# A change to a kernel

A Trainium2 kernel in raw Bass. Each change is traced through the code before it is run; then its result is given, and at the end why.

## The inputs

From the reference program:

~~~python
D_MODEL = 1024
BATCH = 1
SEQ = 256
DEPTH = 2
CHUNK = 64
N_MIXERS = 2
N_HEADS = 16
HEAD_DIM = D_MODEL // N_HEADS
IDX_HEADS = 8
IDX_DIM = 64
TOPK_MAX = 256
Q_BLOCK = 128
ATTN_SPLITS = (D_MODEL, 2 * D_MODEL, 3 * D_MODEL,
               3 * D_MODEL + IDX_HEADS * IDX_DIM,
               3 * D_MODEL + IDX_HEADS * IDX_DIM + IDX_DIM)
ATTN_PROJ = 3 * D_MODEL + IDX_HEADS * IDX_DIM + IDX_DIM + IDX_HEADS
SSM_WIDTH = D_MODEL
SSM_GROUP = 16
SSM_GROUPS = SSM_WIDTH // SSM_GROUP
SSM_STATE = 64
SSM_GROUP_BLOCK = 16
D_FF = 2816
CONV_WIDTH = 3
EPS = 1e-6
kernel_name = 'hybrid_dsa_s5_convffn_adaln'
_drawn_inputs = setup_inputs
def setup_inputs(seed: int = 0) -> dict:
    key = jax.random.key(seed)
    ks = jax.random.split(key, 24)
    f32 = jnp.float32
    n_attn = (DEPTH + 1) // 2
    n_ssm = DEPTH // 2
    G, P, GS = SSM_GROUPS, SSM_STATE, SSM_GROUP
    def nrm(k, shape, std):
        return std * jax.random.normal(k, shape, f32)
    lam_im_base = math.pi * jnp.arange(P, dtype=f32)
    return {
        'x': nrm(ks[0], (BATCH, SEQ, D_MODEL), 1.0),
        'c': nrm(ks[1], (BATCH, D_MODEL), 1.0),
        'mod_w': nrm(ks[2], (DEPTH, D_MODEL, 6 * D_MODEL), 0.5 * D_MODEL ** -0.5),
        'mod_b': nrm(ks[3], (DEPTH, 6 * D_MODEL), 0.02),
        'norm_mix_g': 1.0 + nrm(ks[4], (DEPTH, D_MODEL), 0.02),
        'norm_ffn_g': 1.0 + nrm(ks[5], (DEPTH, D_MODEL), 0.02),
        'attn_w_in': nrm(ks[6], (n_attn, D_MODEL, ATTN_PROJ), D_MODEL ** -0.5),
        'attn_w_out': nrm(ks[7], (n_attn, D_MODEL, D_MODEL), D_MODEL ** -0.5),
        'ssm_w_in': nrm(ks[8], (n_ssm, D_MODEL, SSM_WIDTH), D_MODEL ** -0.5),
        'ssm_lam_re': -0.5 + nrm(ks[9], (n_ssm, G, P), 0.01),
        'ssm_lam_im': lam_im_base + nrm(ks[10], (n_ssm, G, P), 0.01),
        'ssm_log_dt': jax.random.uniform(ks[11], (n_ssm, G), f32,
                                         minval=math.log(1e-3), maxval=math.log(1e-1)),
        'ssm_b_re': nrm(ks[12], (n_ssm, G, P, GS), (2.0 * GS) ** -0.5),
        'ssm_b_im': nrm(ks[13], (n_ssm, G, P, GS), (2.0 * GS) ** -0.5),
        'ssm_c_re': nrm(ks[14], (n_ssm, G, GS, P), 0.5),
        'ssm_c_im': nrm(ks[15], (n_ssm, G, GS, P), 0.5),
        'ssm_d': nrm(ks[16], (n_ssm, G, GS), 1.0),
        'ssm_w_glu': nrm(ks[17], (n_ssm, SSM_WIDTH, 2 * D_MODEL), SSM_WIDTH ** -0.5),
        'ffn_w_up': nrm(ks[18], (DEPTH, D_MODEL, 2 * D_FF), D_MODEL ** -0.5),
        'ffn_conv_w': nrm(ks[19], (DEPTH, CONV_WIDTH, 2 * D_FF), CONV_WIDTH ** -0.5),
        'ffn_conv_b': nrm(ks[20], (DEPTH, 2 * D_FF), 0.02),
        'ffn_w_down': nrm(ks[21], (DEPTH, D_FF, D_MODEL), D_FF ** -0.5),
        'final_g': 1.0 + nrm(ks[22], (D_MODEL,), 0.02),
    }
def setup_inputs(seed=0):
    import zlib
    import numpy as np
    out = dict(_drawn_inputs(seed))
    spreads = {}
    factors = {'norm_mix_g': 2.717,
     'norm_ffn_g': 6.643,
     'ssm_lam_re': 200.0,
     'ffn_conv_b': 7.192,
     'final_g': 24.568,
     'ssm_lam_im': 64.0,
     'ssm_log_dt': 64.0,
     'ssm_b_re': 64.0,
     'ssm_b_im': 64.0,
     'ssm_c_re': 64.0,
     'ssm_c_im': 64.0}
    for name, (base, spread) in spreads.items():
        noise = np.random.default_rng([zlib.crc32(name.encode()), seed]).standard_normal(out[name].shape)
        drawn = base * np.exp(spread * noise) if base else spread * noise
        out[name] = __import__('jax').numpy.asarray(drawn.astype(out[name].dtype))
    for name, factor in factors.items():
        out[name] = (out[name] * factor).astype(out[name].dtype)
    return out
~~~

## The kernel

This version passes the check below. Parts that the changes do not touch are left out, as marked.

~~~python
from contextlib import ExitStack
import numpy as np
import concourse.bass as bass
from concourse import mybir
from concourse.bass import ds
F32 = mybir.dt.float32
F32R = mybir.dt.float32r
ALU = mybir.AluOpType
ACT = mybir.ActivationFunctionType
AX = mybir.AxisListType
P = 128
D = 1024
KT = D // P
T = 256
HEADS, HD = 16, 64
PAIRS = HEADS // 2
IH = 8
KEEP = T // 4
FF = 2816
FT = FF // P
EPS = 1e-6
RAW, SPL = 6, 3
N_IN = 30
# ... lines 24 to 30 left out
W_SIN = W_FFN0 + N_FFN
# ... lines 32 to 34 left out
S_KI, S_WI, S_QI, S_Q, S_K, S_V = 0, 1, 2, 6, 14, 22
CH = 6 * D // 512
MS = 4
C_PROJ, C_ATT, C_FFN = 4, 6, 14
LCH = 4
NJ = T // LCH
PR = 32
TWO_PI = 6.283185307179586
# ... lines 43 to 48 left out
PRM = ["lr", "li", "ldt", "dt", "th", "mag", "sin", "cos", "are", "aim", "cre", "cim", "rho", "frac",
       "t0", "t1", "t2", "t3"]
PRM_IN = 3
def build(nc, t):
    with ExitStack() as ctx:
        def sb(name, shape, dt=F32):
            return ctx.enter_context(nc.sbuf_tensor(name, shape, dt))
        def sem(name):
            return ctx.enter_context(nc.semaphore(name))
        x = sb("x", [P, KT, T])
        hh = sb("hh", [P, KT, T], F32R)
        hl = sb("hl", [P, KT, T], F32R)
        raw = sb("raw", [P, RAW, 1024])
        whi = sb("whi", [P, SPL, 1024], F32R)
        wlo = sb("wlo", [P, SPL, 1024], F32R)
# ... lines 64 to 70 left out
        ident = sb("ident", [P, P])
        ones = sb("ones", [P, P])
        craw = sb("craw", [P, KT])
        cond = sb("cond", [P, KT, 3])
        picks = sb("picks", [P, 2])
        prm = sb("prm", [P, len(PRM), PR])
        conv = sb("conv", [P, 2, 4, 2 * FT])
        modc = sb("modc", [P, 2 * 48])
        modb = sb("modb", [P, 2 * 48])
        gains = sb("gains", [P, 5, KT])
        amul = sb("amul", [P, 4, KT])
# ... lines 82 to 84 left out
        jrow = sb("jrow", [P, NJ])
        slope = sb("slope", [P, HEADS])
        epsc = sb("epsc", [P, 1])
        idle = sb("idle", [P, 1])
        zrow = sb("zrow", [1, 512], mybir.dt.bfloat16)
        tmp = tmp8[:].rearrange("p (k t) -> p k t", k=KT)
# ... lines 91 to 95 left out
        qkv = carve(cur, N_IN * T).rearrange("p (n t) -> p n t", n=N_IN)
# ... lines 97 to 115 left out
        tab = carve(cur, 4096)
# ... lines 117 to 132 left out
        u = ffn[:].rearrange("p (m j l) -> p m j l", m=KT, l=LCH)
        cb = ffn[:, 0:1024].rearrange("p (a e t) -> p a e t", a=2, e=2)
        sg = ffn[:, 1024:1536].rearrange("p (a t) -> p a t", a=2)
        ab = ffn[:, 1536:2048].rearrange("p (a t) -> p a t", a=2)
        mslot = ([mraw[:, s, :] for s in range(MS)],
# ... lines 138 to 143 stand in the diff
            return prm[:, PRM.index(name), :]
        acc = ctx.enter_context(nc.psum_tensor("acc", [P, 4, 512], F32))
        up = ctx.enter_context(nc.psum_tensor("up", [P, 2, 512], F32))
        gv = ctx.enter_context(nc.psum_tensor("gv", [P, 512], F32))
        misc = ctx.enter_context(nc.psum_tensor("misc", [P, 512], F32))
        diag_ready, rstd_ready = sem("diag_ready"), sem("rstd_ready")
        fold_done = sem("fold_done")
        cond_in = sem("cond_in")
        prm_in = sem("prm_in")
        early_in = sem("early_in")
        small_in = sem("small_in")
        m_early = [sem(f"m_early{j}") for j in range(3 * MS)]
        sum_row, csum = sem("sum_row"), sem("csum")
        x_in = sem("x_in")
        w_loaded = [sem(f"w_loaded{j}") for j in range(RAW)]
# ... lines 159 to 164 stand in the diff
        mod_col = sem("mod_col")
        amul_ready = sem("amul_ready")
        set_up = sem("set_up")
        cond_ready = sem("cond_ready")
        prm_v, prm_a = sem("prm_v"), sem("prm_a")
        x_upd = sem("x_upd")
        sq_ready, ssum, rt_ready, ri_norm, hp_ready = (
            sem("sq_ready"), sem("ssum"), sem("rt_ready"), sem("ri_norm"), sem("hp_ready"))
        act_hi, act_lo = sem("act_hi"), sem("act_lo")
        qkv_ready = sem("qkv_ready")
# ... lines 175 to 188 left out
        st_done, st_ready = sem("st_done"), sem("st_ready")
        tab_arg, tab_ready = sem("tab_arg"), sem("tab_ready")
        u_ready = sem("u_ready")
        v_done, v_read, g_ready, g2_ready, rot_s, h_ready = (
            sem("v_done"), sem("v_read"), sem("g_ready"), sem("g2_ready"), sem("rot_s"), sem("h_ready"))
# ... lines 194 to 201 stand in the diff
            def load_w(n, i=0, free=True):
                if free:
                    sp_.wait_ge(lo_ready, n + RAW * i - RAW + 1)
                sp_.dma_start(raw[:, n % RAW, :], t["w"][n + RAW * i, :, :]).then_inc(w_loaded[n % RAW], 16)
            def load_m(c, i=0):
                for s in range(MS):
# ... lines 208 to 226 stand in the diff
            with sp_.Fori(0, 4) as i:
                for n in range(RAW, 2 * RAW):
                    load_w(n, i)
            for n in range(W_OUT, W_OUT + RAW):
                load_w(n)
            def load_att(c, i=0):
                for s in range(MS):
                    sp_.wait_ge(mod_used, (c - 2 + 2 * i) * MS + s + 1)
                    sp_.dma_start(mslot[c % 2][s], t["mw"][(c + 2 * i) * MS + s, :, :]).then_inc((m_loaded, m_odd)[c % 2][s], 16)
            with sp_.Fori(0, 3) as i:
# ... lines 237 to 249 left out
            first = W_SIN + 3
# ... lines 251 to 261 left out
        def _(pe):
            def three(out, n, cols, xh, xl, first, last, skip=False):
                w_h, w_l = whi[:, n % SPL, cols:cols + P], wlo[:, n % SPL, cols:cols + P]
# ... lines 265 to 267 left out
            def project(out, n, i=0, phase=None):
                pe.wait_ge(lo_ready, n + RAW * i + 1)
                for k in range(KT):
                    if phase is not None:
                        pe.wait_ge(act_lo, KT * phase + k + 1)
                    mm = three(out, n, k * P, hh[:, k, :], hl[:, k, :], k == 0, k == KT - 1)
                mm.then_inc(slot_used, 1)
            def gemv(c, i=0, slots=range(MS)):
# ... lines 276 to 278 left out
                for s in slots:
# ... lines 280 to 292 left out
                    for kk in range(2):
                        k = 2 * s + kk
                        j = k % 4
                        mm = pe.matmul(gv[32 * j:32 * j + 2, :], cond[:, k, 1 - odd:3 - odd],
# ... lines 297 to 299 left out
            def columns(pair, i=0):
                pe.wait_ge(gm_ready, pair + i + 1)
                if pair:
                    pe.wait_ge(mod_col, pair + i)
                for q in range(4):
                    mm = pe.matmul(misc[:, 2 * q:2 * q + 2], gm[:, q * P:(q + 1) * P], picks[:], start=True, stop=True)
                mm.then_inc(cols_done, 1)
            def open_bank(bank):
                pe.matmul(bank, zrow[:, 0:P], zrow[:], start=True, stop=True, skip_group_check=True)
            def part(out, n, tiles, phase):
                pe.wait_ge(lo_ready, n + 1)
                for k in tiles:
                    pe.wait_ge(act_lo, KT * phase + k + 1)
                    mm = three(out, n, k * P, hh[:, k, :], hl[:, k, :], k == 0, k == KT - 1, skip=True)
                    if k == KT - 1:
                        mm.then_inc(slot_used, 1)
            def project_two(outs, n, phase, opened=False, tiles=range(KT)):
                pe.wait_ge(lo_ready, n + 2)
                for k in tiles:
                    pe.wait_ge(act_lo, KT * phase + k + 1)
                    for j in range(2):
                        mm = three(outs[j], n + j, k * P, hh[:, k, :], hl[:, k, :], k == 0 and not opened,
                                   k == KT - 1, skip=True)
# ... lines 323 to 336 stand in the diff
                if meanwhile:
                    meanwhile()
                if n:
                    spread_root(n, spread)
            def spread_root(n, spread):
                for h in range(2):
# ... lines 343 to 366 stand in the diff
            pe.wait_ge(qkv_ready, RAW)
            for qt in range(2):
                mm = pe.transpose(misc[:, qt * P:(qt + 1) * P], qkv[:, S_WI, qt * P:(qt + 1) * P], ident[:])
            mm.then_inc(idx_done, 1)
            for step, (qt, keys) in enumerate(((1, T), (0, P))):
# ... lines 372 to 374 left out
                for h in range(IH):
                    r = HD * (h % 2)
                    mm = pe.matmul(acc[:, h % 4, (h // 4) * T:(h // 4) * T + keys],
                                   qkv[r:r + HD, S_QI + h // 2, qt * P:(qt + 1) * P], qkv[r:r + HD, S_KI, 0:keys],
                                   start=True, stop=True)
                mm.then_inc(idx_done, 1)
            pe.wait_ge(wit_ready, 1)
            columns(C_PROJ // 2)
            with pe.Fori(1, N_IN // RAW) as i:
                for n in range(RAW):
                    pe.wait_ge(qkv_ready, n - 1 + RAW * i)
# ... lines 386 to 388 left out
            def scores(p, a):
# ... lines 390 to 398 left out
                for kt in range(2):
                    mm = pe.transpose(acc[:, 2 * a + kt, 384:512], stage[:, a, 2, kt * P:(kt + 1) * P], ident[:])
                mm.then_inc(s_done, 1)
            def turn(p, a):
                pe.wait_ge(p_ready, 4 * (p + 1))
                pe.wait_ge(act_lo, KT + p)
                for e in range(2):
                    for b, src in ((0, T), (1, 0), (2, P)):
                        mm = pe.transpose(up[:, e, b * P:(b + 1) * P], sp[:, a, e, src:src + P], ident[:])
                mm.then_inc(tr_done, 1)
            def values(p, a):
                pe.wait_ge(tr_out, p + 1)
                pe.wait_ge(v_ready, p + 1)
                for e in range(2):
# ... lines 413 to 416 left out
                    mm = pe.matmul(up[rows, 1, 384:512], v1, pt[:, a, e, 2 * P:3 * P], start=False, stop=True)
# ... lines 418 to 461 left out
            def ffn_phase(layer, base, phase):
# ... lines 463 to 465 left out
                def down_step(par, n, i, s, last=False):
                    pe.wait_ge(lo_ready, n + RAW * i + 1)
                    pe.wait_ge(a_lo, FT * layer + s + 1)
                    for m in range(KT):
                        mm = three(acc[:, m // 2, (m % 2) * T:(m % 2 + 1) * T], n, m * P, ah[:, par, :], al[:, par, :],
# ... lines 471 to 498 left out
            def lag_kernels(mts):
                for mt in mts:
                    for q in range(4):
                        pair = mt * 4 + q
                        for r in range(2):
                            mm = pe.matmul(up[32 * q:32 * q + 32, mt // 4, (mt % 4) * P:(mt % 4 + 1) * P],
# ... lines 505 to 511 left out
            def transpose_b(mt):
# ... lines 513 to 515 left out
                for r, bank in ((0, gv), (1, misc)):
                    for q in range(4):
                        mm = pe.transpose(bank[:, q * P:(q + 1) * P], bpow_r[:, r, (4 * mt + q) * P:(4 * mt + q + 1) * P],
                                          ident[:])
                mm.then_inc(bt_done, 1)
            def stack_u(mt):
                pe.wait_ge(u_ready, mt + 1)
                for q in range(4):
                    for l in range(LCH):
                        mm = pe.matmul(acc[32 * l:32 * l + 32, mt % 2, T + q * NJ:T + (q + 1) * NJ],
                                       ident[:, 32 * q:32 * q + 32], u[:, mt, :, l], start=True, stop=True)
                mm.then_inc(st_done, 1)
            def inject(mt):
# ... lines 529 to 533 left out
                for r in range(2):
                    for q in range(4):
                        c = (4 * mt + q) * P
                        mm = pe.matmul(acc[:, 2 + mt % 2, (2 * q + r) * NJ:(2 * q + r + 1) * NJ],
# ... lines 538 to 548 left out
            def emit(mt):
# ... lines 550 to 553 left out
                for l in range(LCH):
                    for r in range(2):
                        for q in range(4):
                            pair = mt * 4 + q
                            mm = pe.matmul(y[32 * q:32 * q + 32, :, l], cpow[:, (l + 1) % 4, r, pair * 32:pair * 32 + 32],
                                           hst[:, r, q, :], start=False, stop=(l == LCH - 1 and r == 1),
                                           skip_group_check=True)
# ... lines 561 to 582 left out
            for m in range(KT):
                for g in range(2):
                    if m >= 2:
                        pe.wait_ge(glu_s, m - 1)
                    if m == 0 and g == 0:
                        part(acc[:, 2, 0:T], W_GLU + 2, range(2), 4)
                        project_two((acc[:, 0, 0:T], acc[:, 1, 0:T]), W_GLU, 4, tiles=range(KT - 1, KT))
                    elif m == 1 and g == 0:
                        part(acc[:, 2, 0:T], W_GLU + 2, range(2, KT), 4)
                    elif m > 0:
                        project(acc[:, 2 * (m % 2) + g, 0:T], W_GLU + 2 * m + g)
            pe.wait_ge(set_up, 5)
            norm(3, CH, misc[:, T:2 * T])
            ffn_phase(1, W_FFN1, 5)
            norm(4, CH, misc[:, T:2 * T])
        @block.scalar
        def _(act):
            def split_hi(n, i=0, ring=True):
                act.wait_ge(w_loaded[n % RAW], 16 * (n // RAW + 1 + i))
                if ring:
                    act.wait_ge(slot_used, n + RAW * i - SPL + 1)
                act.activation(whi[:, n % SPL, :], raw[:, n % RAW, :], ACT.Copy).then_inc(hi_ready, 1)
            def row_out(pair, i=0):
                act.wait_ge(mod_used, 2 * MS * (pair + i + 1))
                if pair:
                    act.wait_ge(cols_done, pair + i)
                act.activation(gm[:], gv[:], ACT.Copy).then_inc(gm_ready, 1)
            def load_m(c, i=0):
                for s in range(MS):
                    act.dma_start(mslot[c % 2][s], t["mw"][(c + i) * MS + s, :, :]).then_inc((m_loaded, m_odd)[c % 2][s], 16)
            def square(norm, k):
                if norm == 0:
                    if k % 2 == 0:
                        act.wait_ge(x_in, 64)
                else:
                    act.wait_ge(x_upd, KT * (norm - 1) + k + 1)
# ... lines 619 to 625 stand in the diff
            def fetch_root():
                act.activation(idle[:], epsc[:], ACT.Sqrt)
            def norm_hi(norm, phase, sh):
# ... lines 629 to 657 stand in the diff
                    act.wait_ge(mod_used, MS * (C_PROJ + 1))
                    load_m(C_PROJ + 2)
            for step, keys in enumerate((T, P)):
                act.wait_ge(idx_done, step + 2)
                if step:
                    row_out(C_PROJ // 2)
                    load_m(C_PROJ + 3)
# ... lines 665 to 677 stand in the diff
                    act.activation(sp[:, a, e, 0:T], sp[:, a, e, 0:T], ACT.Exp, bias=nmx[:, a, e:e + 1],
                                   accum_out=rs[:, a, e:e + 1]).then_inc(exp_done, 1)
                    act.activation(sp[:, a, e, T:T + P], sp[:, a, e, T:T + P], ACT.Exp,
                                   bias=nmx[:, a, 2 + e:3 + e], accum_out=rs[:, a, 2 + e:3 + e]).then_inc(exp_done, 1)
            def turned_out(p, a):
                act.wait_ge(tr_done, p + 1)
                act.activation(pt[:, a, :, :], up[:, :, 0:384], ACT.Copy).then_inc(tr_out, 1)
                act.wait_ge(pv_done, p + 1)
                act.activation(hh_f[:, ds(p * T, T)].rearrange("p (b t) -> p b t", b=2), up[:, :, 384:512],
                               ACT.Copy).then_inc(act_hi, 1)
            act.activation(idle[:], epsc[:], ACT.Exp)
# ... lines 689 to 712 left out
            def ffn_phase(layer, base):
                def chain_a(par, s, need):
                    act.wait_ge(slot_used, need)
                    for e in range(2):
                        act.activation(cb[:, par, e, :], up[:, par, e * T:(e + 1) * T], ACT.Identity,
                                       scale=conv[:, layer, 2, ds(s + e * FT, 1)],
                                       bias=conv[:, layer, 3, ds(s + e * FT, 1)]).then_inc(tap, 1)
# ... lines 720 to 825 left out
        def _(dve):
            def split_lo(n, i=0):
                dve.wait_ge(hi_ready, n + RAW * i + 1)
                dve.tensor_tensor(wlo[:, n % SPL, :], raw[:, n % RAW, :], whi[:, n % SPL, :].bitcast(F32),
                                  ALU.subtract).then_inc(lo_ready, 1)
            def col_out(pair, i=0):
                dve.wait_ge(cols_done, pair + i + 1)
                dve.tensor_tensor(modc[:, ds(8 * (pair + i), 8)].rearrange("p (e q) -> p q e", e=2),
                                  misc[:, 0:8].rearrange("p (q e) -> p q e", e=2),
                                  modb[:, ds(8 * (pair + i), 8)].rearrange("p (e q) -> p q e", e=2),
                                  ALU.add).then_inc(mod_col, 1)
            def scale_columns(norm, sc):
                dve.wait_ge(mod_col, (sc + 8) // 8)
                dve.scalar_tensor_tensor(amul[:, norm, :], modc[:, sc:sc + KT], 1.0, gains[:, norm, :],
                                         ALU.add, ALU.mult).then_inc(amul_ready, 1)
            def normalise(norm):
                dve.wait_ge(rt_ready, norm + 1)
                dve.reciprocal(rt[:], rt[:]).then_inc(ri_norm, 1)
                dve.wait_ge(ri_norm, norm + 1)
                for h in range(2):
                    dve.tensor_scalar(diag[:, h, :], ident[:], rt[:, h:h + 1], None, ALU.mult).then_inc(diag_ready, 1)
            def scaled(norm, k, spread=misc[:, T:2 * T]):
                dve.scalar_tensor_tensor(tmp[:, k, :], x[:, k, :], amul[:, norm, k:k + 1], spread,
                                         ALU.mult, ALU.mult).then_inc(hp_ready, 1)
            def low_in(k, phase, sh):
                dve.wait_ge(act_hi, KT * phase + k + 1)
# ... lines 852 to 858 stand in the diff
                for k in range(KT):
                    low_in(k, phase, sh)
                    if k + 2 < KT:
                        scaled(norm, k + 2)
                    if k == 3 and third is not None:
                        split_lo(third)
            dve.memset(gv[:], 0.0).then_inc(set_up, 1)
            dve.memset(zrow[:], 0.0).then_inc(set_up, 1)
            dve.memset(cond[:, :, 0], 0.0).then_inc(set_up, 1)
            dve.memset(cond[:, :, 2], 0.0).then_inc(set_up, 1)
# ... lines 869 to 899 left out
            step(dve.tensor_tensor(pr("t0"), pr("t0"), pr("t1"), ALU.add))
            step(dve.reciprocal(pr("t3"), pr("t0")))
            step(dve.tensor_scalar(pr("t2"), pr("are"), -1.0, None, ALU.add))
            step(dve.tensor_tensor(pr("t0"), pr("t2"), pr("lr"), ALU.mult))
            step(dve.tensor_tensor(pr("t1"), pr("aim"), pr("li"), ALU.mult))
            step(dve.tensor_tensor(pr("t0"), pr("t0"), pr("t1"), ALU.add))
            step(dve.tensor_tensor(pr("cre"), pr("t0"), pr("t3"), ALU.mult))
            step(dve.tensor_tensor(pr("t0"), pr("aim"), pr("lr"), ALU.mult))
            step(dve.tensor_tensor(pr("t1"), pr("t2"), pr("li"), ALU.mult))
# ... lines 909 to 931 stand in the diff
            dve.wait_ge(wit_ready, 1)
            for step, (qt, keys, off) in enumerate(((1, T, 0), (0, P, T))):
                dve.wait_ge(idx_relu, step + 1)
                for h in range(IH):
# ... lines 936 to 939 left out
                    else:
                        dve.wait_ge(idx_acc, step * 8 + h)
                        dve.scalar_tensor_tensor(out, r, wit[:, qt, h:h + 1], out, ALU.mult, ALU.add).then_inc(idx_acc, 1)
# ... lines 943 to 947 left out
            def top_k(i, slots):
                for n in slots:
                    if n < 4:
                        dve.wait_ge(sel, 2 + 8 * (i - 1) + 2 * n)
                    split_lo(n + SPL, i)
# ... lines 953 to 958 left out
            with dve.Fori(1, N_IN // RAW - 1) as i:
                top_k(i, range(RAW))
            top_k(N_IN // RAW - 1, range(RAW - 1))
            dve.wait_ge(sel, 34)
# ... lines 963 to 968 stand in the diff
                                             ALU.mult, ALU.add).then_inc(bias_ready, 1)
                dve.wait_ge(s_done, p + 1)
                if not (isinstance(p, int) and p < 2):
                    dve.wait_ge(tr_done, p - 1)
                for e in range(2):
                    dve.wait_ge(bias_ready, 2 * p + e + 1)
                    dve.scalar_tensor_tensor(sp[:, a, e, :], acc[:, 2 * a + e, 0:384], HD ** -0.5, bm[:, a, e, :],
                                             ALU.mult, ALU.add).then_inc(sp_ready, 1)
# ... lines 977 to 979 left out
            def v_out(p, a):
                if not (isinstance(p, int) and p < 2):
                    dve.wait_ge(pv_done, p - 1)
                dve.tensor_copy(vsb[:, a, :, :], acc[:, 2 * a:2 * a + 2, 384:512]).then_inc(v_ready, 1)
# ... lines 984 to 1038 left out
            def ffn_phase(layer, base):
# ... lines 1040 to 1093 left out
                for k in range(KT):
                    if k < KT - 2:
                        dve.wait_ge(fold_done, 3 * layer + k // 2 + 1)
                    else:
                        dve.wait_ge(slot_used, base + N_FFN)
                    residual(acc[:, k // 2, (k % 2) * T:(k % 2 + 1) * T], k, 48 * layer + 40)
            ffn_phase(0, W_FFN0)
            scale_columns(2, 48)
            scale_columns(3, 48 + 32)
            split_lo(W_SIN + 1)
            split_lo(W_SIN + 2)
            normalise(2)
            norm_out(2, 3, 56)
            def lags_out():
                dve.wait_ge(k_done, 1)
                dve.wait_ge(kz, 1)
                for q in (0, 2):
# ... lines 1111 to 1117 stand in the diff
                    dve.wait_ge(g2_ready, 8 * mt)
                pairs = slice(4 * mt, 4 * mt + 4)
                v = acc[:, 2 + mt % 2, :].rearrange("p (q r j) -> p q r j", q=4, r=2)
                shape = [P, 4, 2, NJ]
                dve.tensor_tensor(va, v, tcos_v[:, pairs, :].unsqueeze(2).broadcast_to(shape), ALU.mult).then_inc(v_read, 1)
                dve.tensor_tensor(vb, v, tsin_v[:, pairs, :].unsqueeze(2).broadcast_to(shape), ALU.mult).then_inc(v_read, 1)
                dve.wait_ge(v_read, 2 * mt + 2)
                dve.tensor_tensor(va[:, :, 0, :], va[:, :, 0, :], vb[:, :, 1, :], ALU.add).then_inc(g_ready, 1)
                dve.tensor_tensor(va[:, :, 1, :], va[:, :, 1, :], vb[:, :, 0, :], ALU.subtract).then_inc(g_ready, 1)
# ... lines 1127 to 1129 left out
                for q in range(4):
                    for r in range(2):
                        p_ = 4 * mt + q
                        dve.tensor_tensor_scan(g2[:, r, q, :],
                                               prm[:, PRM.index("rho"), p_:p_ + 1].broadcast_to([P, NJ]),
                                               va[:, q, r, :], 0.0, ALU.mult, ALU.add).then_inc(g2_ready, 1)
# ... lines 1136 to 1169 left out
            for m in range(KT):
# ... lines 1171 to 1175 left out
                dve.scalar_tensor_tensor(x[:, m, :], ab[:, m % 2, :], modc[:, 64 + m:65 + m], x[:, m, :],
                                         ALU.mult, ALU.add).then_inc(x_upd, 1)
# ... lines 1178 to 1184 left out
            for k in range(KT):
                dve.scalar_tensor_tensor(tmp[:, k, :], x[:, k, :], gains[:, 4, k:k + 1], misc[:, T:2 * T],
                                         ALU.mult, ALU.mult).then_inc(fin_ready, 1)
        @block.gpsimd
        def _(pool):
            tabs = [0]
            def tab_step(ins):
                ins.then_inc(tab_arg, 1)
                tabs[0] += 1
                if tabs[0] < TAB_STEPS:
                    pool.wait_ge(tab_arg, tabs[0])
            turns = arena[:, 13 * 1024:15 * 1024]
# ... lines 1197 to 1202 stand in the diff
            tab_step(pool.tensor_tensor(tsin, turns, tsin, ALU.subtract))
            tab_step(pool.tensor_scalar(turns, turns, 0.25, None, ALU.add))
            tab_step(pool.tensor_scalar(tcos, turns, ROUND, -ROUND, ALU.add, ALU.add))
            tab_step(pool.tensor_tensor(tcos, turns, tcos, ALU.subtract))
            for j, s in enumerate((S_Q, S_K, S_V)):
                for a in range(2):
                    pool.wait_ge(qkv_ready, s + a + 1)
                    pool.tensor_copy(stage[:, a, j, :], qkv[:, s + a, :]).then_inc(stage_ready, 1)
            pool.wait_ge(qkv_ready, N_IN)
            with pool.Fori(1, PAIRS // 2) as i:
                for a in range(2):
                    pool.wait_ge(s_done, 2 * i + a - 1)
                    for j, s in enumerate((S_Q, S_K, S_V)):
                        pool.tensor_copy(stage[:, a, j, :], qkv_f[:, ds((s + a + 2 * i) * T, T)]).then_inc(stage_ready, 1)
# ... lines 1217 to 1246 left out
            pool.wait_ge(act_lo, 16)
# ... lines 1248 to 1259 left out
                times(c_at(k + 1), c_at(k), "are", "aim", True)
            assert cnt[0] == PW_K
            pool.wait_ge(mod_used, 2 * CH * MS)
            pool.memset(mraw[:].rearrange("p a b -> p (a b)"), 0.0).then_inc(kz, 1)
            pool.wait_ge(k_done, 1)
# ... lines 1265 to 1271 stand in the diff
                sh4 = [P, 2, 4, NJ]
                pool.tensor_tensor(rot1, g2, tcos_v[:, pairs, :].unsqueeze(1).broadcast_to(sh4), ALU.mult).then_inc(rot_s, 1)
                pool.tensor_tensor(rot2, g2, tsin_v[:, pairs, :].unsqueeze(1).broadcast_to(sh4), ALU.mult).then_inc(rot_s, 1)
                pool.wait_ge(rot_s, 2 * mt + 2)
                if mt:
                    pool.wait_ge(y_done, mt)
                pool.tensor_tensor(hst[:, 0, :, 1:NJ], rot1[:, 0, :, 0:NJ - 1], rot2[:, 1, :, 0:NJ - 1],
                                   ALU.subtract).then_inc(h_ready, 1)
                pool.tensor_tensor(hst[:, 1, :, 1:NJ], rot1[:, 1, :, 0:NJ - 1], rot2[:, 0, :, 0:NJ - 1],
                                   ALU.add).then_inc(h_ready, 1)
# ... lines 1282 to 1284 left out
TAB_STEPS = 6
# ... lines 1286 to 1291 left out
def _ffn_weights(up, down):
    u, d = _weights(up), down.reshape(FT, P, D)
    order = [u[0], u[FT], u[1], u[FT + 1]]
# ... lines 1295 to 1302 left out
def _blocks(a):
# ... lines 1304 to 1307 left out
    return out.reshape(P, 1024)
def layout(i):
    f = np.float32
    w_in = i["attn_w_in"][0]
    qi0 = 3 * D
    ki0 = qi0 + IH * HD
    ki, wi = w_in[:, ki0:ki0 + HD], w_in[:, ki0 + HD:]
    w_first = np.concatenate([ki, ki, wi, np.zeros((D, P - IH), f), w_in[:, qi0:ki0], w_in[:, 0:qi0]], axis=1)
    glu = _weights(i["ssm_w_glu"][0])
    glu = glu.reshape(2, KT, P, D)[::-1].transpose(1, 0, 2, 3).reshape(N_GLU, P, D)
    stream = [*_weights(w_first), *_weights(i["attn_w_out"][0]),
# ... lines 1319 to 1326 stand in the diff
    conv = np.concatenate([i["ffn_conv_w"], i["ffn_conv_b"][:, None]], axis=1)
    slopes = (2.0 ** (-8.0 * np.arange(1, HEADS + 1, dtype=f) / HEADS)).astype(f)
    return {
        "w": np.stack(stream),
        "mw": mw,
        "x": i["x"][0].T.reshape(KT, P, T).transpose(1, 0, 2),
        "cond": _columns(i["c"][0]),
        "modb": _columns(mod_b).reshape(P, 96),
        "ident": np.eye(P, dtype=f),
        "ones": np.ones((P, P), f),
        "picks": np.stack([np.arange(P) % 32 == 0, np.arange(P) % 32 == 1], axis=1).astype(f),
# ... lines 1338 to 1367 left out
~~~

## The check

Each version is built for the chip and then run in the instruction-level simulator with its race detector on. The run must end, and the outputs must be finite and agree with the reference within bounds. A version can fail by a data race, a semaphore race, a deadlock, NaN or inf, wrong values, a read of memory that it has not written, or a refusal by the build. The simulator fills memory that was never written with NaN and refuses most reads of bytes that still belong to an earlier tile. The race detector takes semaphore waits and drains, with what follows from them, as order. Queue order serves between TensorE's matmuls and transposes, except in the row-tile case below; on another engine it does not order a compute instruction's write after an earlier compute instruction's read, whatever the distance. It also counts as data races, when nothing orders them, two engines on one PSUM bank and 32-partition quadrant, reads included; two matmuls from different row tiles of one tiling mode into one bank and quadrant; and two Pool instructions in which different Q7 cores both read or both write the same 16 partitions, the cores being counted from each operand's start partition. A wait on an engine's compute instruction covers its earlier compute instructions. Most reads of SBUF or PSUM bytes last written under another tensor's name are refused, padding included.

## Change 1, to the kernel above

~~~diff
--- before.py
+++ after.py
@@ -138,6 +138,9 @@
                  [tmp8[:, 0:1024], tmp8[:, 1024:2048], ffn[:, 0:1024], ffn[:, 1024:2048]])
         early = arena[:, 0:3 * MS * 1024].rearrange("p (s n) -> p s n", n=1024)
         qkv_f = arena[:, 0:N_IN * T]
+        raw_half = raw[:].rearrange("p s (h c) -> p s h c", h=2)
+        whi_half = whi[:].rearrange("p s (h c) -> p (s h) c", h=2)
+        wlo_half = wlo[:].rearrange("p s (h c) -> p (s h) c", h=2)
         hh_f = hh[:].rearrange("p k t -> p (k t)")
         hl_f = hl[:].rearrange("p k t -> p (k t)")
         def pr(name):
@@ -159,6 +162,9 @@
         m_loaded = [sem(f"m_loaded{j}") for j in range(MS)]
         m_odd = [sem(f"m_odd{j}") for j in range(MS)]
         hi_ready, lo_ready, slot_used = sem("hi_ready"), sem("lo_ready"), sem("slot_used")
+        first_hi, first_lo, first_used = sem("first_hi"), sem("first_lo"), sem("first_used")
+        ones_in = sem("ones_in")
+        w_first = [sem(f"w_first{j}") for j in range(RAW)]
         mod_used = sem("mod_used")
         gm_ready = sem("gm_ready")
         cols_done = sem("cols_done")
@@ -194,8 +200,9 @@
         y_done, yv_ready, yg_ready = sem("y_done"), sem("yv_ready"), sem("yg_ready")
         sig_ready, glu_s = sem("sig_ready"), sem("glu_s")
         fin_ready, out_done = sem("fin_ready"), sem("out_done")
-        N_PRM, N_EARLY, N_SMALL = 2, 6, 4
+        N_PRM, N_ONES, N_EARLY, N_SMALL = 2, 3, 3, 4
         N_SSM = 4
+        idx_bank = [acc[:, 0, 0:T], acc[:, 1, 0:T], acc[:, 2, 0:T], acc[:, 3, 0:T], up[:, 0, 0:T], up[:, 1, 0:T]]
         block = ctx.enter_context(nc.Block())
         @block.sync
         def _(sp_):
@@ -208,19 +215,26 @@
                     if not (isinstance(c, int) and isinstance(i, int) and c + i == 0):
                         sp_.wait_ge(mod_used, (c + i - 1) * MS + s + 1)
                     sp_.dma_start(mraw[:, s, :], t["mw"][(c + i) * MS + s, :, :]).then_inc(m_loaded[s], 16)
-            sp_.dma_start(craw[:], t["cond"]).then_inc(cond_in, 16)
-            for dst, name in ((prm[:, 0:PRM_IN, :], "prm"), (jrow[:], "jrow")):
-                sp_.dma_start(dst, t[name]).then_inc(prm_in, 16)
-            load_m(0)
-            for dst, name in ((modb[:], "modb"), (ones[:], "ones"), (ident[:], "ident"), (gains[:], "gains"),
-                              (epsc[:], "epsc"), (picks[:], "picks")):
-                sp_.dma_start(dst, t[name]).then_inc(early_in, 16)
+            def load_half(n, h):
+                sp_.dma_start(raw_half[:, n, h, :], t["w"][n, :, 512 * h:512 * h + 512]).then_inc(
+                    (w_first, w_loaded)[h][n], 16)
+            def load_early(c):
+                for s in range((c - 1) * MS, c * MS):
+                    sp_.dma_start(early[:, s, :], t["mw"][MS + s, :, :]).then_inc(m_early[s], 16)
             for k in range(0, KT, 2):
                 sp_.dma_start(x[:, k:k + 2, :], t["x"][:, k:k + 2, :]).then_inc(x_in, 16)
-            for s in range(3 * MS):
-                sp_.dma_start(early[:, s, :], t["mw"][MS + s, :, :]).then_inc(m_early[s], 16)
+            load_m(0)
+            for dst, name in ((ones[:], "ones"), (ident[:], "ident"), (epsc[:], "epsc")):
+                sp_.dma_start(dst, t[name]).then_inc(ones_in, 16)
+            load_early(1)
+            for dst, name in ((modb[:], "modb"), (gains[:], "gains"), (picks[:], "picks")):
+                sp_.dma_start(dst, t[name]).then_inc(early_in, 16)
             for n in range(RAW):
-                load_w(n, free=False)
+                load_half(n, 0)
+            load_early(2)
+            load_early(3)
+            for n in range(RAW):
+                load_half(n, 1)
             for dst, name in ((conv[:], "conv"), (dcol[:], "dcol"), (slope[:], "slope"), (ndist, "ndist")):
                 sp_.dma_start(dst, t[name]).then_inc(small_in, 16)
             load_m(4)
@@ -323,14 +337,16 @@
                         if k == KT - 1:
                             mm.then_inc(slot_used, 1)
             def norm(n, pairs, spread, meanwhile=None):
-                pe.wait_ge(gm_ready, pairs)
+                if pairs:
+                    pe.wait_ge(gm_ready, pairs)
                 for k in range(KT):
                     pe.wait_ge(sq_ready, KT * n + k + 1)
                     mm = pe.matmul(gv[32 * (k % 4):32 * (k % 4) + 1, 0:T], ones[:, 0:1], tmp[:, k, :],
                                    start=(k < 4), stop=(k >= 4))
                 mm.then_inc(ssum, 1)
                 pe.wait_ge(sum_row, n + 1)
-                pe.wait_ge(mod_col, pairs)
+                if pairs:
+                    pe.wait_ge(mod_col, pairs)
                 for h in range(2):
                     mm = pe.matmul(misc[:, 8 + h:9 + h], gm[:, h * P:(h + 1) * P], picks[:, 0:1], start=True, stop=True)
                 mm.then_inc(csum, 1)
@@ -343,24 +359,34 @@
                     pe.wait_ge(diag_ready, 2 * n + h + 1)
                     mm = pe.matmul(spread[:, h * P:(h + 1) * P], ones[:], diag[:, h, :], start=True, stop=True)
                 mm.then_inc(rstd_ready, 1)
+            def half(n, h):
+                pe.wait_ge((first_lo, lo_ready)[h], n + 1)
+                for kk in range(4):
+                    k = 4 * h + kk
+                    pe.wait_ge(act_lo, k + 1)
+                    w_h, w_l = whi_half[:, n, kk * P:(kk + 1) * P], wlo_half[:, n, kk * P:(kk + 1) * P]
+                    pe.matmul(idx_bank[n], w_h, hh[:, k, :], start=(k == 0), stop=False, skip_group_check=True)
+                    pe.matmul(idx_bank[n], w_h, hl[:, k, :], start=False, stop=False, skip_group_check=True)
+                    mm = pe.matmul(idx_bank[n], w_l, hh[:, k, :], start=False, stop=(k == KT - 1), skip_group_check=True)
+                mm.then_inc((first_used, slot_used)[h], 1)
             pe.wait_ge(set_up, 4)
+            pe.wait_ge(ones_in, 16 * N_ONES)
+            pe.wait_ge(early_in, 16 * N_EARLY)
+            norm(0, 0, None)
             pe.wait_ge(cond_ready, 1)
             gemv(0)
+            spread_root(0, misc[:, T:2 * T])
             gemv(1)
-            pe.wait_ge(early_in, 16 * N_EARLY)
             columns(0)
-            norm(0, 1, None)
+            for n in range(RAW):
+                half(n, 0)
+            pe.wait_ge(gm_ready, 1)
             gemv(2)
-            spread_root(0, up[:, 0, 0:T])
             gemv(3)
+            pe.wait_ge(hp_ready, 4)
             columns(1)
             for n in range(RAW):
-                if n >= 2:
-                    pe.wait_ge(qkv_ready, n - 1)
-                if n == 0:
-                    project_two((up[:, 0, 0:T], up[:, 1, 0:T]), 0, 0)
-                elif n > 1:
-                    project(up[:, n % 2, 0:T], n)
+                half(n, 1)
                 if n == 3:
                     gemv(C_PROJ)
             pe.wait_ge(mod_col, C_PROJ // 2)
@@ -619,7 +645,8 @@
                 act.activation(tmp[:, k, :], x[:, k, :], ACT.Square).then_inc(sq_ready, 1)
             def root(norm):
                 act.wait_ge(ssum, norm + 1)
-                act.wait_ge(cols_done, 1 if norm == 0 else C_FFN // 2 if norm == 1 else CH)
+                if norm:
+                    act.wait_ge(cols_done, C_FFN // 2 if norm == 1 else CH)
                 act.activation(gm[:, 0:T], gv[:, 0:T], ACT.Copy).then_inc(sum_row, 1)
                 act.wait_ge(csum, norm + 1)
                 act.activation(rt[:], misc[:, 8:10], ACT.Sqrt, scale=1.0 / D, bias=epsc[:, 0:1]).then_inc(rt_ready, 1)
@@ -629,29 +656,54 @@
                 for k in range(KT):
                     act.wait_ge(hp_ready, KT * norm + k + 1)
                     act.activation(hh[:, k, :], tmp[:, k, :], ACT.Identity, bias=modc[:, sh + k:sh + k + 1]).then_inc(act_hi, 1)
+            act.dma_start(craw[:], t["cond"]).then_inc(cond_in, 16)
+            for dst, name in ((prm[:, 0:PRM_IN, :], "prm"), (jrow[:], "jrow")):
+                act.dma_start(dst, t[name]).then_inc(prm_in, 16)
             act.wait_ge(cond_in, 16)
             act.activation(cond[:, :, 1], craw[:], ACT.Silu).then_inc(cond_ready, 1)
             act.wait_ge(prm_in, 16 * N_PRM)
             act.activation(pr("dt"), pr("ldt"), ACT.Exp).then_inc(prm_a, 1)
             act.wait_ge(prm_v, 1)
             act.activation(pr("mag"), pr("t0"), ACT.Exp).then_inc(prm_a, 1)
+            for k in range(KT):
+                square(0, k)
             act.wait_ge(prm_v, PRM_SIN)
             act.activation(pr("sin"), pr("t2"), ACT.Sin).then_inc(prm_a, 1)
             act.activation(pr("cos"), pr("t3"), ACT.Sin).then_inc(prm_a, 1)
+            act.wait_ge(ones_in, 16 * N_ONES)
+            root(0)
+            def first_half(n, h):
+                act.wait_ge((w_first, w_loaded)[h][n], 16)
+                if h:
+                    act.wait_ge(first_used, n + 1)
+                act.activation(whi_half[:, n, :], raw_half[:, n, h, :], ACT.Copy).then_inc((first_hi, hi_ready)[h], 1)
+            def first_in(k):
+                act.wait_ge(hp_ready, k + 1)
+                sh = 4 + k if k < 4 else 8 + k
+                act.activation(hh[:, k, :], tmp[:, k, :], ACT.Identity, bias=modc[:, sh:sh + 1]).then_inc(act_hi, 1)
+            act.wait_ge(csum, 1)
             row_out(0)
-            for k in range(KT):
-                square(0, k)
-            act.wait_ge(early_in, 16 * N_EARLY)
-            root(0)
+            first_half(0, 0)
+            first_half(1, 0)
+            act.wait_ge(mod_col, 1)
+            for k in range(4):
+                first_in(k)
+            for n in range(2, RAW):
+                first_half(n, 0)
             row_out(1)
-            for n in range(SPL):
-                split_hi(n, ring=False)
+            first_half(0, 1)
+            first_half(1, 1)
             act.wait_ge(mod_col, 2)
-            norm_hi(0, 0, 8)
+            for k in range(4, KT):
+                first_in(k)
+            for n in range(2, RAW):
+                first_half(n, 1)
             for n in range(RAW):
                 act.wait_ge(slot_used, n + 1)
-                act.activation(qkv[:, n, :], up[:, n % 2, 0:T], ACT.Copy).then_inc(qkv_ready, 1)
-                split_hi(n + SPL)
+                act.activation(qkv[:, n, :], idx_bank[n], ACT.Copy).then_inc(qkv_ready, 1)
+                if n % 2:
+                    act.wait_ge(w_loaded[n // 2], 16 * 2)
+                    act.activation(whi[:, n // 2, :], raw[:, n // 2, :], ACT.Copy).then_inc(hi_ready, 1)
                 if n == 3:
                     act.wait_ge(act_lo, KT)
                     load_m(C_PROJ + 1)
@@ -665,13 +717,20 @@
                     act.wait_ge(idx_acc, 8)
                 act.activation(rbuf[:, :, :, 0:keys], acc[:].rearrange("p b (h t) -> p b h t", h=2)[:, :, :, 0:keys],
                                ACT.Relu, scale=HD ** -0.5).then_inc(idx_relu, 1)
-            act.wait_ge(tab_arg, TAB_STEPS)
-            act.activation(tab, tab, ACT.Sin, scale=TWO_PI * (1 - 2 ** -23)).then_inc(tab_ready, 1)
-            with act.Fori(1, N_IN // RAW) as i:
+            def tile_out(n, i=0):
+                act.wait_ge(slot_used, n + RAW * i + 1)
+                act.activation(qkv_f[:, ds((n + RAW * i) * T, T)], up[:, n % 2, 0:T], ACT.Copy).then_inc(qkv_ready, 1)
+                split_hi(n + SPL, i)
+            with act.Fori(1, N_IN // RAW - 1) as i:
                 for n in range(RAW):
-                    act.wait_ge(slot_used, n + RAW * i + 1)
-                    act.activation(qkv_f[:, ds((n + RAW * i) * T, T)], up[:, n % 2, 0:T], ACT.Copy).then_inc(qkv_ready, 1)
-                    split_hi(n + SPL, i)
+                    tile_out(n, i)
+            for n in range(N_IN - RAW, N_IN):
+                tile_out(n)
+                part = n - N_IN + RAW - 1
+                if 0 <= part < 4:
+                    act.wait_ge(tab_arg, TAB_STEPS)
+                    piece = tab[:, part * 1024:(part + 1) * 1024]
+                    act.activation(piece, piece, ACT.Sin, scale=TWO_PI * (1 - 2 ** -23)).then_inc(tab_ready, 1)
             def exps(p, a):
                 act.wait_ge(mx_ready, 2 * (p + 1))
                 for e in range(2):
@@ -852,7 +911,7 @@
                 dve.scalar_tensor_tensor(hl[:, k, :], tmp[:, k, :], modc[:, sh + k:sh + k + 1],
                                          hh[:, k, :].bitcast(F32), ALU.add, ALU.subtract).then_inc(act_lo, 1)
             def norm_out(norm, phase, sh, third=None):
-                dve.wait_ge(amul_ready, norm + 1)
+                dve.wait_ge(amul_ready, norm + 2)
                 dve.wait_ge(rstd_ready, norm + 1)
                 scaled(norm, 0)
                 scaled(norm, 1)
@@ -909,23 +968,39 @@
             step(dve.tensor_tensor(pr("t0"), pr("t0"), pr("t1"), ALU.subtract))
             step(dve.tensor_tensor(pr("cim"), pr("t0"), pr("t3"), ALU.mult))
             assert np_[0] == PRM_STEPS
+            def first_half(n, h):
+                dve.wait_ge((first_hi, hi_ready)[h], n + 1)
+                dve.tensor_tensor(wlo_half[:, n, :], raw_half[:, n, h, :], whi_half[:, n, :].bitcast(F32),
+                                  ALU.subtract).then_inc((first_lo, lo_ready)[h], 1)
+            def first_scale(h):
+                dve.wait_ge(mod_col, h + 1)
+                dve.scalar_tensor_tensor(amul[:, 0, 4 * h:4 * h + 4], modc[:, 8 * h:8 * h + 4], 1.0,
+                                         gains[:, 0, 4 * h:4 * h + 4], ALU.add, ALU.mult).then_inc(amul_ready, 1)
+                dve.wait_ge(amul_ready, h + 1)
+                for k in range(4 * h, 4 * h + 4):
+                    scaled(0, k)
+            def first_low(k):
+                sh = 4 + k if k < 4 else 8 + k
+                dve.wait_ge(act_hi, k + 1)
+                dve.scalar_tensor_tensor(hl[:, k, :], tmp[:, k, :], modc[:, sh:sh + 1],
+                                         hh[:, k, :].bitcast(F32), ALU.add, ALU.subtract).then_inc(act_lo, 1)
             dve.wait_ge(early_in, 16 * N_EARLY)
-            col_out(0)
-            scale_columns(0, 0)
+            dve.wait_ge(ones_in, 16 * N_ONES)
             normalise(0)
-            dve.wait_ge(amul_ready, 1)
             dve.wait_ge(rstd_ready, 1)
-            for k in range(KT):
-                scaled(0, k, up[:, 0, 0:T])
-            col_out(1)
-            split_lo(0)
-            split_lo(1)
-            for k in range(KT):
-                low_in(k, 0, 8)
-                if k == 3:
-                    split_lo(2)
-            for n in range(RAW):
-                split_lo(n + SPL)
+            for h in range(2):
+                col_out(h)
+                first_scale(h)
+                first_half(0, h)
+                first_low(4 * h)
+                first_low(4 * h + 1)
+                first_half(1, h)
+                first_low(4 * h + 2)
+                first_low(4 * h + 3)
+                for n in range(2, RAW):
+                    first_half(n, h)
+            for n in range(RAW, RAW + SPL):
+                split_lo(n)
             dve.wait_ge(idx_done, 1)
             dve.tensor_scalar(wit, misc[:, 0:T].rearrange("p (q n) -> p q n", q=2)[:, :, 0:IH], float(IH) ** -0.5, None,
                               ALU.mult).then_inc(wit_ready, 1)
@@ -963,6 +1038,7 @@
             dve.tensor_scalar(msk, scr, TAKEN, MASKED, ALU.not_equal, ALU.mult).then_inc(sel, 1)
             dve.wait_ge(sel, 35)
             dve.wait_ge(small_in, 16 * N_SMALL)
+            dve.wait_ge(tab_arg, TAB_STEPS)
             def masked(p, a):
                 for e in range(2):
                     dve.scalar_tensor_tensor(bm[:, a, e, :], ndist, slope[:, ds(2 * p + e, 1)], msk,
@@ -1111,7 +1187,7 @@
                     rows = slice(32 * q, 32 * q + 32)
                     dve.tensor_copy(kbd[rows, :, :, 32 * q:32 * q + 32],
                                     up[rows, :, :].rearrange("p b (m l n) -> p (b m) l n", m=4, l=LCH)).then_inc(k_out, 1)
-            dve.wait_ge(tab_ready, 1)
+            dve.wait_ge(tab_ready, 4)
             def turn_in(mt):
                 dve.wait_ge(v_done, mt + 1)
                 if mt:
@@ -1197,6 +1273,7 @@
             ang = turns.rearrange("p (n j) -> p n j", j=NJ)
             shape = [P, PR, NJ]
             pool.wait_ge(prm_v, PRM_SIN)
+            pool.wait_ge(qkv_ready, RAW)
             tab_step(pool.tensor_tensor(ang, pr("frac").unsqueeze(2).broadcast_to(shape),
                                         jrow[:].unsqueeze(1).broadcast_to(shape), ALU.mult))
             tab_step(pool.tensor_scalar(tsin, turns, ROUND, -ROUND, ALU.add, ALU.add))
@@ -1265,7 +1342,7 @@
             times(c_at(0), c_at(3), "are", "aim", True)
             assert cnt[0] == PW_ALL
             step(pool.memset(hst[:, :, :, 0:1], 0.0))
-            pool.wait_ge(tab_ready, 1)
+            pool.wait_ge(tab_ready, 4)
             for mt in range(KT):
                 pool.wait_ge(g2_ready, 8 * (mt + 1))
                 pairs = slice(4 * mt, 4 * mt + 4)
@@ -1319,8 +1396,11 @@
               *_ffn_weights(i["ffn_w_up"][0], i["ffn_w_down"][0]), *_weights(i["ssm_w_in"][0]), *glu,
               *_ffn_weights(i["ffn_w_up"][1], i["ffn_w_down"][1])]
     order = [1, 0, 2, 3, 4, 5]
-    mod_w = i["mod_w"].reshape(2, D, 6, D)[:, :, order].reshape(2, D, 6 * D)
-    mod_b = i["mod_b"].reshape(2, 6, D)[:, order].reshape(2, 6 * D)
+    mod_w = i["mod_w"].reshape(2, D, 6, D)[:, :, order].reshape(2, D, CH, 512)
+    mod_b = i["mod_b"].reshape(2, 6, D)[:, order].reshape(2, CH, 512)
+    first = [0, 2, 1, 3, *range(4, CH)]
+    mod_w = np.stack([mod_w[0][:, first], mod_w[1]]).reshape(2, D, 6 * D)
+    mod_b = np.stack([mod_b[0][first], mod_b[1]]).reshape(2, 6 * D)
     mw = mod_w.reshape(2, MS, 2, P, CH, 512).transpose(0, 4, 1, 3, 2, 5).reshape(2 * CH * MS, P, 1024)
     q = np.arange(P)[:, None]
     ndist = -np.abs(np.concatenate([q + P - np.arange(T)[None], q - np.arange(P)[None]], axis=1)).astype(f)
~~~

### Trace

1. Hunks in order.
   - `raw_half`, `whi_half` and `wlo_half` are half-tile views. `whi_half` index n is slot n//2, half n%2.
   - Ten semaphores are added: `first_hi/lo/used`, `ones_in`, `w_first[6]`.
   - `N_ONES`=3, `N_EARLY`=3; `idx_bank` is acc banks 0..3 and up banks 0..1, columns 0:256.
   - SP: new load order, half-tile loads; cond and prm move to the ACT queue.
   - PE: `norm` skips its pair waits at 0; `half` is new; norm 0 runs before gemv 0; spread goes to `misc[:, T:2T]`.
   - ACT: `root(0)` loses the `cols_done` wait; startup is rewritten; tiles 24..29 are unrolled with Sin in four pieces.
   - DVE: `amul_ready` threshold is norm+2; startup rewritten; `tab_arg` wait before `masked`; `tab_ready` becomes 4.
   - Pool: waits `qkv_ready` 6 before the tables, and `tab_ready` 4.
   - Layout: layer-0 modulation chunks are permuted by `first`.

2. SP: can the queue stall? x, `load_m(0)` (c+i==0, no wait), constants, early slots and both halves carry no waits. `load_m(4)` waits `mod_used` 13..16, from gemv(3). gemv(0..3) use `mraw` and `early`, whose loads precede it. No cycle here. Three DMAs share `early_in` and three share `ones_in`; every wait asks for 48, the full sum, as the Trainium skill (DMA page) requires.

3. Who reads `ident`, `ones`, `epsc`? PE and DVE wait on both semaphores. ACT waits `ones_in` 48 before `root(0)`; its rewritten startup reads none of `modb`, `gains` or `picks`. ACT waits `cond_in` before `craw` and `prm_in` 32 before `ldt`. Closed for these reads.

4. Norm 0. ACT squares write `tmp` after `x_in` 64 (4 DMAs). PE's eight matmuls use gv rows 0, 32, 64, 96, with start for k<4. `ssum` 1 lets ACT copy gv to gm, giving `sum_row` 1; PE then writes misc 8:10 and raises `csum` 1. ACT reads misc 8:10, giving `rt_ready` 1; DVE builds diag. Could gemv(0) overwrite gv while ACT reads it? PE already passed `pe.wait_ge(sum_row, n + 1)`. Could `row_out(0)` overwrite gm under the csum matmuls? `act.wait_ge(csum, 1)` stands before it. The other rows of gv are zeroed by `set_up`. gemv's start flags are left out.

5. misc bank sharing. `spread_root(0, ...)` waits `diag_ready` 1 and 2, so ACT's read is over. `columns(0)` writes misc 0:8 with start=True: could that destroy the spread at 256:512? By the Trainium skill (PSUM page), `first_mm` clears bits and not data, and nothing accumulates on the spread. DVE waits `rstd_ready` 1 and `cols_done` 1 before reading misc, so PE is not writing then. PE's next misc write is `columns(1)`, behind `pe.wait_ge(hp_ready, 4)`: col_out(0) and scaled 0..3 are complete. DVE then waits `cols_done` 2, and reads for scaled 4..7. PE's following misc writes are the transposes after `qkv_ready` 6, behind `half(5,1)`, which waited `act_lo` 8. No collision.

6. gv and gm later. `row_out(0)` reads gv at `mod_used` 8; PE waits `gm_ready` 1 before gemv(2). `row_out(1)` waits `mod_used` 16 and `cols_done` 1; PE reaches gemv(4) only after `columns(1)`, which waited `gm_ready` 2. Ordered.

7. Startup cycle check.
   - PE: columns(0), half(0..5,0), gemv 2 and 3, columns(1), half(0..5,1).
   - ACT: row_out(0), first halves 0 and 1, `mod_col` 1, first_in 0..3, halves 2..5, row_out(1).
   - DVE: col_out(0), scaled 0..3, half 0, lows 0 and 1, half 1, lows 2 and 3, halves 2..5.
   - `half(n,0)` needs `first_lo` n+1 and `act_lo` up to 4; both come without row_out(1). Its `mod_used` 16 follows the PE halves. In round two DVE's `first_half(0,1)` needs `hi_ready` 1, which ACT emits before its `mod_col` 2 wait; that wait is met by col_out(1), earlier on DVE. Nothing circles.

8. Weight slots. For n=0, h=1, ACT overwrites `whi_half[:,0]` after `first_used` 1, and DVE's wlo write inherits it through `hi_ready` 1. Middle n=3 needs `first_used` 4; last n=5 needs 6, likewise. Next tiles: n=1 waits `slot_used` 2, then writes whi slot 0 (halves 0 and 1, both used) from raw 0 at `w_loaded[0]`≥32. n=3 writes slot 1 after 4; n=5 writes slot 2 after 6. `hi_ready` reaches 9, matching `split_lo(6..8)`. The reload of raw[0] waits `lo_ready` 1; DVE's half-0 read precedes that and itself followed ACT's read. Nothing overtakes, and 16 was already met before the next increment starts.

9. PSUM of `half`. Each tile has its own bank, start only at k=0 and last stop at k=7; PE never writes the bank ACT is copying. Pair-0 index matmuls reuse acc only after `qkv_ready` 6. In the Fori, i=1 n=0 writes up bank 0 after 6, so copy 4 is complete. Column offsets kk*P within half h are blocks k=4h+kk, the same as k*P in `project`.

10. Unrolled tiles. Tile 24: `split_hi(27)` waits `w_loaded[3]` at 16*(4+1)=80; the old form, n=0 i=4, gives 16*(0+1+4)=80. Tile 29: n+3=32 waits index 2 at 96; old (8//6+1+4)=6, also 96. Parities and slots agree since 24 is a multiple of 6. Parts 0..3 fall at tiles 25..28 and cover 4096 columns; `tab_ready` reaches 4, the value DVE and Pool demand.

11. Table scratch. Old ACT waited `tab_arg` 6 before tile 6's `qkv_ready` 7, so old consumers inherited that. New Pool starts after `qkv_ready` 6 and ACT waits at tile 25. Who writes `turns` (arena 13312..15359) newly unordered? `masked` and sp writes have the new DVE wait. msk follows split_lo up to tile 31, whose `hi_ready` 32 comes after ACT's wait at tile 25. qkv ends at 7680. Pool's first `stage` write waits only `qkv_ready` 7, and the final table step reads `turns` with no wait behind it; an overlap of stage and turns would be a write after read. Stage's address and the middle of top_k are left out, so this stays unseen. Deadlock is excluded: Pool's gate, `qkv_ready` 6, does not need the tables.

12. Modulation columns. Original order is scale, shift; chunks 0,1 are scale and 2,3 shift. `first` gives scale-low, shift-low, scale-high, shift-high. col_out lays pair 0 as modc 0:4 scale, 4:8 shift; pair 1 as 8:12 and 12:16. `first_scale(h)` reads 8h:8h+4; shifts use 4+k (4..7) and 8+k (12..15). mod_b is permuted alike, layer 1 untouched. Shapes (2,D,12,512) reshape back to 6D. Values hold.

13. `amul_ready`: norm 0 now adds two. Norm 2 waits 4, met by `scale_columns(2)` as the fourth increment; norm 3 waits 5, the fifth. Norm 1 waits 3 likewise.

14. tmp reuse: `load_m(C_PROJ+1)` writes tmp8 after `act_lo` 8, so both readers, ACT through `act_hi` and DVE, are finished.

15. Weighing: startup, banks, counts and layout all close. The riskiest new access is DVE's spread read in misc beside `columns(1)`, closed by `pe.wait_ge(hp_ready, 4)`. The residual doubt is the unseen placement of `stage` against `turns`, which would be a data race. The forecast is a pass.

Verdict before the run: it passes the check (chance of passing: 79 in 100).

### Result

The version passed the check. It also gave the right result on a Trainium2 chip.

## Why change 1 passed

A near version failed with a semaphore race:

~~~text
SemaphoreRace: Activation (I-3931) waits for semaphore $122 w_loaded0 >= 16, which can be met by SP (I-70) (incremented it to 16) and also by SP (I-84) (incremented it to 32): on hardware the wait may pass after either.
~~~

From that version to this one:

~~~diff
--- before.py
+++ after.py
@@ -165,4 +165,5 @@
         first_hi, first_lo, first_used = sem("first_hi"), sem("first_lo"), sem("first_used")
         ones_in = sem("ones_in")
+        w_first = [sem(f"w_first{j}") for j in range(RAW)]
         mod_used = sem("mod_used")
         gm_ready = sem("gm_ready")
@@ -216,5 +217,6 @@
                     sp_.dma_start(mraw[:, s, :], t["mw"][(c + i) * MS + s, :, :]).then_inc(m_loaded[s], 16)
             def load_half(n, h):
-                sp_.dma_start(raw_half[:, n, h, :], t["w"][n, :, 512 * h:512 * h + 512]).then_inc(w_loaded[n], 16)
+                sp_.dma_start(raw_half[:, n, h, :], t["w"][n, :, 512 * h:512 * h + 512]).then_inc(
+                    (w_first, w_loaded)[h][n], 16)
             def load_early(c):
                 for s in range((c - 1) * MS, c * MS):
@@ -623,5 +625,5 @@
         def _(act):
             def split_hi(n, i=0, ring=True):
-                act.wait_ge(w_loaded[n % RAW], 16 * (n // RAW + 2 + i))
+                act.wait_ge(w_loaded[n % RAW], 16 * (n // RAW + 1 + i))
                 if ring:
                     act.wait_ge(slot_used, n + RAW * i - SPL + 1)
@@ -672,5 +674,5 @@
             root(0)
             def first_half(n, h):
-                act.wait_ge(w_loaded[n], 16 * (h + 1))
+                act.wait_ge((w_first, w_loaded)[h][n], 16)
                 if h:
                     act.wait_ge(first_used, n + 1)
@@ -701,5 +703,5 @@
                 act.activation(qkv[:, n, :], idx_bank[n], ACT.Copy).then_inc(qkv_ready, 1)
                 if n % 2:
-                    act.wait_ge(w_loaded[n // 2], 16 * 3)
+                    act.wait_ge(w_loaded[n // 2], 16 * 2)
                     act.activation(whi[:, n // 2, :], raw[:, n // 2, :], ACT.Copy).then_inc(hi_ready, 1)
                 if n == 3:
~~~

The place most easily broken is the half-tile load. `load_half(0, 0)` and `load_half(0, 1)` are both issued on SP with no wait between them, so both can be in flight. In the near version both raised `w_loaded[n]`, and ACT's `first_half(0, 0)` waited `16 * (h + 1)`, which is 16. The message names that wait, with I-70 (to 16) and I-84 (to 32) as the two increments that could meet it. They are likely the two halves of tile 0: five first halves and eight early loads lie between them, so they are 14 apart, as printed.

The line that prevents it is `(w_first, w_loaded)[h][n], 16)`: each half has its own semaphore, and ACT waits for 16 on that one. The later counts drop by one DMA to match, `16 * (n // RAW + 1 + i)` and `16 * 2`. The next raise of `w_loaded[0]`, the reload as tile 6, waits `lo_ready` 1, which comes after ACT's wait of 16.

The deciding rule is in the message and in the Trainium skill's DMA page: 16 counts up to 16 engines that finish independently, so two DMAs in flight on one semaphore can fill a count before the first has fully landed. The near version was not run on a chip.

The trace in hindsight. Step 8 did most: it ordered the tile-6 reload after the 16 on `w_loaded[0]`, and its 32, 80 and 96 thresholds (with step 10) recount correctly. Step 2 applied the full-sum rule to `early_in` and `ones_in`, but no step asked why two unwaited halves need `w_first`, and step 15 put the main risk in `misc` instead. Step 11 rested on left-out lines for the address of `stage`. The pass settles for the checker that `stage` writes do not race the last read of `turns`; the right result on the chip is consistent with that but does not prove it. Step 4 left gemv's unprinted start flags open, and the correct values settle those.

To carry over. When one load is split into two DMAs issued with no wait between them and the consumer waits for the first part alone, check that each part has its own semaphore, and recount every later threshold on the one that is reused.
